# A change to a kernel

A Trainium2 kernel in Tile. Each change is traced through the code before it is run; then its result is given, and at the end why.

## The inputs

From the reference program:

~~~python
D_MODEL = 1024
BATCH = 1
SEQ = 1024
DEPTH = 1
ML_HEADS = 4
ML_DIM = 64
ML_WIDTH = ML_HEADS * ML_DIM
ML_CHUNK = 64
CONV_W = 4
DA_HEADS = 4
DA_QK_DIM = 32
DA_V_DIM = 2 * DA_QK_DIM
DA_WIDTH = DA_HEADS * DA_V_DIM
NSA_HEADS = 8
NSA_GROUPS = 2
NSA_REP = NSA_HEADS // NSA_GROUPS
NSA_DIM = 64
NSA_WIDTH = NSA_HEADS * NSA_DIM
NSA_KV = NSA_GROUPS * NSA_DIM
CMP_BLOCK = 32
CMP_STRIDE = 16
CMP_HIDDEN = 4 * NSA_DIM
SEL_BLOCK = 64
SEL_TOPK = 16
WINDOW = 512
Q_BLOCK = 128
D_MIX = ML_WIDTH + DA_WIDTH + NSA_WIDTH
D_FF = 4 * D_MODEL
EPS = 1e-6
FORCE_SCORE = 1e4
IN_SIZES = (ML_WIDTH, ML_WIDTH, ML_WIDTH, ML_WIDTH, ML_HEADS, ML_HEADS,
            2 * DA_HEADS * DA_QK_DIM, 2 * DA_HEADS * DA_QK_DIM, DA_WIDTH,
            NSA_WIDTH, NSA_KV, NSA_KV, NSA_KV, NSA_KV, NSA_KV, NSA_KV, 3 * NSA_HEADS)
IN_COLS = sum(IN_SIZES)
kernel_name = 'hybrid_mlstm_diffattn_nsa_block'
F32 = jnp.float32
_drawn_inputs = setup_inputs
def setup_inputs(seed: int = 0) -> dict:
    key = jax.random.key(seed)
    ks = jax.random.split(key, 18)
    def nrm(k, shape, scale):
        return jax.random.normal(k, shape, F32) * scale
    x = nrm(ks[0], (BATCH, SEQ, D_MODEL), 1.0)
    norm1 = 1.0 + nrm(ks[1], (DEPTH, D_MODEL), 0.02)
    w_in = nrm(ks[2], (DEPTH, D_MODEL, IN_COLS), D_MODEL ** -0.5)
    ml_conv = nrm(ks[3], (DEPTH, CONV_W, 2 * ML_WIDTH), CONV_W ** -0.5)
    ig_bias = nrm(ks[4], (DEPTH, ML_HEADS), 0.1)
    fg_bias = jnp.linspace(3.0, 6.0, ML_HEADS, dtype=F32)[None, :] + nrm(ks[5], (DEPTH, ML_HEADS), 0.01)
    ml_gate_bias = jnp.concatenate([ig_bias, fg_bias], axis=-1)
    ml_norm = 1.0 + nrm(ks[6], (DEPTH, ML_WIDTH), 0.02)
    da_lambda = nrm(ks[7], (DEPTH, 4, DA_QK_DIM), 0.1)
    da_norm = 1.0 + nrm(ks[8], (DEPTH, DA_WIDTH), 0.02)
    nsa_pe = nrm(ks[9], (DEPTH, 2, CMP_BLOCK, NSA_DIM), 0.1)
    nsa_w1 = nrm(ks[10], (DEPTH, 2, CMP_BLOCK * NSA_DIM, CMP_HIDDEN), (CMP_BLOCK * NSA_DIM) ** -0.5)
    nsa_w2 = nrm(ks[11], (DEPTH, 2, CMP_HIDDEN, NSA_DIM), CMP_HIDDEN ** -0.5)
    w_out = nrm(ks[12], (DEPTH, D_MIX, D_MODEL), D_MIX ** -0.5)
    norm2 = 1.0 + nrm(ks[13], (DEPTH, D_MODEL), 0.02)
    w_ff1 = nrm(ks[14], (DEPTH, D_MODEL, D_FF), D_MODEL ** -0.5)
    w_ff2 = nrm(ks[15], (DEPTH, D_FF, D_MODEL), D_FF ** -0.5)
    final_norm = 1.0 + nrm(ks[16], (D_MODEL,), 0.02)
    return {'x': x, 'norm1': norm1, 'w_in': w_in, 'ml_conv': ml_conv, 'ml_gate_bias': ml_gate_bias,
            'ml_norm': ml_norm, 'da_lambda': da_lambda, 'da_norm': da_norm, 'nsa_pe': nsa_pe,
            'nsa_w1': nsa_w1, 'nsa_w2': nsa_w2, 'w_out': w_out, 'norm2': norm2,
            'w_ff1': w_ff1, 'w_ff2': w_ff2, 'final_norm': final_norm}
def setup_inputs(seed=0):
    import zlib
    import numpy as np
    out = dict(_drawn_inputs(seed))
    spreads = {}
    factors = {'ml_norm': 83.631,
     'da_norm': 110.864,
     'nsa_pe': 38.638,
     'norm2': 12.252,
     'final_norm': 23.56,
     'nsa_w1': 3.465,
     'nsa_w2': 2.956}
    for name, (base, spread) in spreads.items():
        noise = np.random.default_rng([zlib.crc32(name.encode()), seed]).standard_normal(out[name].shape)
        drawn = base * np.exp(spread * noise) if base else spread * noise
        out[name] = jnp.asarray(drawn.astype(out[name].dtype))
    for name, factor in factors.items():
        out[name] = (out[name] * factor).astype(out[name].dtype)
    return out
~~~

## The kernel

This version passes the check below. Parts that the changes do not touch are left out, as marked.

~~~python
import math
from contextlib import ExitStack
import concourse.bass as bass
import concourse.tile as tile
from concourse import mybir
from concourse._compat import with_exitstack
F32 = mybir.dt.float32
F32R = mybir.dt.float32r
BF16 = mybir.dt.bfloat16
AF = mybir.ActivationFunctionType
ALU = mybir.AluOpType
AX = mybir.AxisListType
PSUM = bass.MemoryType.PSUM
P = 128
S = 1024
D = 1024
NT = S // P
KT = D // P
DFF = 4096
EPS = 1e-6
NEG = -1e30
LAM_INIT = 0.8 - 0.6 * math.exp(-0.3 * 0)
C_MLQ, C_MLK, C_MLV, C_MLO, C_MLI = 0, 256, 512, 768, 1024
C_DAQ, C_DAK, C_DAV = 1032, 1288, 1544
C_NSQ, C_KC, C_VC, C_KS, C_VS, C_KW, C_VW, C_NSG = 1800, 2312, 2440, 2568, 2696, 2824, 2952, 3080
def f32(ap):
    return ap.bitcast(F32)
# ... lines 28 to 48 left out
):
# ... lines 50 to 56 left out
    def rows_bc(src, n, off=0):
        return bass.AP(tensor=src.tensor, offset=src.offset + off, ap=[[0, P], [1, n]])
    const = ctx.enter_context(tc.tile_pool(name="const", bufs=1))
    sm = ctx.enter_context(tc.tile_pool(name="sm", bufs=3))
    up = ctx.enter_context(tc.tile_pool(name="up", bufs=32))
    mm = ctx.enter_context(tc.tile_pool(name="mm", bufs=6, space=PSUM))
    dr = ctx.enter_context(tc.tile_pool(name="dr", bufs=1, space=bass.MemoryType.DRAM))
    mix_d = dr.tile([2, S, 512], F32, name="mix_d")
    da_d = dr.tile([2, 2, 2, P, S], F32, name="da_d")
    nq_d = dr.tile([2, 4, P, S], F32, name="nq_d")
    act_d = dr.tile([4, DFF // (2 * P), P, 2, 512], F32, name="act_d")
    x2_d = dr.tile([S, D], F32, name="x2_d")
    UW = 1056
    def unit(name, shape=(P, 1024), dt=F32):
        v = up.tile([P, UW], dt, tag="u", name=name)[:, 0:math.prod(shape[1:])]
        return v.rearrange("p (a b) -> p a b", a=shape[1]) if len(shape) == 3 else v
    groups = {}
    turns = {}
    def bank(name, shape=(P, 512), tag="d"):
        ids = groups[tag]
        turns[tag] = turns.get(tag, -1) + 1
        i = ids[turns[tag] % len(ids)]
        return mm.tile(list(shape), F32, tag=f"p{i}", name=name, bufs=1)
    def set_banks(**g):
        groups.clear()
        groups.update(g)
# ... lines 83 to 96 left out
    def merged(*streams):
        res = []
        def rec(c, fn):
            return c, (lambda: res.append((c, fn)))
        merge(*[([rec(c, fn) for c, fn in st], w) for st, w in streams])
        return res
    def small(name, n, dt=F32, p=P, bufs=None):
        return sm.tile([p, n], dt, tag=name, name=name, bufs=bufs)
    def hi_lo(src, hi, lo, scale=1.0, eng=nc.vector):
        nc.scalar.activation(hi, src, AF.Copy, scale=scale)
        if scale == 1.0:
            eng.tensor_tensor(lo, src, f32(hi), op=ALU.subtract)
        else:
            nc.vector.scalar_tensor_tensor(lo, src, scale, f32(hi), op0=ALU.mult, op1=ALU.subtract)
    ident = const.tile([P, P], F32, name="ident")
# ... lines 112 to 114 left out
    identb = const.tile([P, P], BF16, name="identb")
    nc.vector.tensor_copy(identb, ident)
    mhalf = const.tile([P, 32], F32, name="mhalf")
    nc.vector.memset(mhalf, -0.5)
    sg0 = const.tile([P, 1], F32, name="sg0")
    tc.keep_in_program_order(nc.scalar.activation(sg0, mhalf[:, 0:1], AF.Sigmoid))
    def rstd_of(name, ss, n, width):
        v = small(name + "_v", n)
        nc.vector.tensor_scalar(v, ss, 1.0 / width, EPS, op0=ALU.mult, op1=ALU.add)
        r = small(name + "_r", n)
        nc.gpsimd.tensor_tensor(r, v, mhalf[:, :n], op=ALU.pow)
        return r
    def norm_pre(name, xt, g_bc, t):
        junk = unit(f"{name}_j{t}")
        ss = small("n_ss", 1)
        nc.scalar.activation(junk, xt, AF.Square, accum_out=ss)
        r = rstd_of("n", ss, 1, D)
        nc.vector.scalar_tensor_tensor(junk, xt, r[:, 0:1], g_bc, op0=ALU.mult, op1=ALU.mult)
        return junk
    def norm_post(name, xs, dst_hi, dst_lo, t):
        h, tt = t // 4, t % 4
        for z in range(2):
            pt = bank(f"{name}_pt{t}_{z}", (P, 4, P))
            for k in range(4):
                kt = 4 * z + k
                nc.tensor.transpose(pt[:, k, :], xs[:, kt * P:(kt + 1) * P], ident)
            his, los = ([d[h][2 * z + u][:, :, tt * P:(tt + 1) * P] for u in range(2)] for d in (dst_hi, dst_lo))
            for u in range(2):
                nc.scalar.copy(his[u], pt[:, 2 * u:2 * u + 2, :])
            for u in range(2):
                nc.vector.tensor_tensor(los[u], pt[:, 2 * u:2 * u + 2, :], f32(his[u]), op=ALU.subtract)
    def T_tiles(name):
        return [[unit(f"{name}{h}_{q}", (P, 2, 512), F32R) for q in range(4)] for h in range(2)]
# ... lines 148 to 150 left out
    xts = []
    def pin_load(dst, src):
        tc.keep_in_program_order(nc.sync.dma_start(dst, src))
    def load_x(t):
        xt = unit(f"x{t}")
        pin_load(xt, x[t * P:(t + 1) * P, :])
        xts.append(xt)
    load_x(0)
    pin_load(g1, rows_bc(norm1, D))
    def T_mov(tiles, kt, h):
        return tiles[h][kt // 2][:, kt % 2, :]
    def T_stat(tiles, kt, t):
        tt = t % 4
        return tiles[t // 4][kt // 2][:, kt % 2, tt * P:(tt + 1) * P]
    NA = 264
    o_sb = [unit(f"o{i}", (P, 4, 256)) for i in range(2)]
    dav, vsw = [], []
    gif = const.tile([P, NT, 8], F32, name="gif")
    gns = const.tile([P, NT, 24], F32, name="gns")
    wstk = ExitStack()
    wT = wstk.enter_context(tc.tile_pool(name="wT", bufs=2))
    mlstk = ExitStack()
    mlp = mlstk.enter_context(tc.tile_pool(name="mlp", bufs=2, side="right"))
    vaug = mlp.tile([P, NT, 4, 65], F32, name="vaug", bufs=1)
    nc.gpsimd.memset(vaug[:, :, :, 64:65], 1.0)
    gb = const.tile([P, 8], F32, name="gb")
    wg = mlp.tile([P, KT, 24], F32, name="wg", bufs=1)
# ... lines 178 to 180 left out
        def load():
            st["raw"] = [unit(f"{name}_raw{q}", (P, 4, NA)) for q in range(2)]
            for q in range(2):
                o = 0
                for c0, c in cols:
                    pin_load(st["raw"][q][:, :, o:o + c], w_in_r[:, 4 * q:4 * q + 4, c0:c0 + c])
                    o += c
        def split():
            st["w"] = [], []
            for q in range(2):
                wh = unit(f"{name}_hi{q}", (P, 4, NA), F32R)
                wl = unit(f"{name}_lo{q}", (P, 4, NA), F32R)
                hi_lo(st["raw"][q][:, :, 0:n], wh[:, :, 0:n], wl[:, :, 0:n], eng=nc.gpsimd if name == "pA" and q == 0 else nc.vector)
                if g0 is not None:
                    hi_lo(wg[:, 4 * q:4 * q + 4, g0:g0 + 8], wh[:, :, n:n + 8], wl[:, :, n:n + 8])
                st["w"][0].append(wh)
                st["w"][1].append(wl)
        def tok(t):
            wh, wl = st["w"]
            pt = bank(f"{name}_p{t}")
            i = 0
            for a, b in ((hTh, wh), (hTl, wh), (hTh, wl)):
                for kt in range(KT):
                    nc.tensor.matmul(pt[:, :NA], T_stat(a, kt, t), b[kt // 4][:, kt % 4, :], start=(i == 0), stop=(i == 23))
                    i += 1
            evac(t, pt)
        return [(0.1, load), (0.1, split)] + [(2.7, lambda t=t: tok(t)) for t in range(NT)]
    def evA(t, pt):
        nc.scalar.activation(o_sb[t // 4][:, t % 4, :], pt[:, 0:256], AF.Sigmoid)
        nc.vector.tensor_tensor(gif[:, t, :], pt[:, 256:264], gb, op=ALU.add)
    def evB(t, pt):
        nc.scalar.copy(vaug[:, t, :, 0:64], pt[:, :256].rearrange("p (h d) -> p h d", h=4))
        nc.vector.tensor_copy(gns[:, t, 0:8], pt[:, 256:264])
    def evC(t, pt):
        if t % 4 == 0:
            dav.append(unit(f"dav{t // 4}", (P, 4, 256)))
        nc.scalar.copy(dav[t // 4][:, t % 4, :], pt[:, :256])
        nc.vector.tensor_copy(gns[:, t, 8:16], pt[:, 256:264])
    def evD(t, pt):
        if t % 4 == 0:
            vsw.append(unit(f"vsw{t // 4}", (P, 4, 256)))
        nc.scalar.copy(vsw[t // 4][:, t % 4, 0:128], pt[:, 0:128])
        nc.vector.tensor_copy(vsw[t // 4][:, t % 4, 128:256], pt[:, 128:256])
        nc.vector.tensor_copy(gns[:, t, 16:24], pt[:, 256:264])
        if t == NT - 1:
            nc.scalar.activation(gns, gns, AF.Sigmoid)
# ... lines 227 to 235 left out
    def warm(n):
        for _ in range(n):
            tc.keep_in_program_order(nc.tensor.matmul(warm_ps, identb, identb[:, None, :].to_broadcast([P, 4, P]),
                                                      start=True, stop=True))
# ... lines 240 to 256 left out
    def proj_T(name, c0, evac):
        st = {}
        def load():
            st["raw"] = wT.tile([P, KT, P], F32, tag="raw", name=f"{name}_raw", bufs=2)
            (pin_load if name[:3] == "pml" else nc.sync.dma_start)(st["raw"], w_in_r[:, :, c0:c0 + P])
        def split():
            wh = wT.tile([P, KT, P], F32R, tag="hi", name=f"{name}_hi", bufs=2)
            wl = wT.tile([P, KT, P], F32R, tag="lo", name=f"{name}_lo", bufs=2)
            hi_lo(st["raw"], wh, wl)
            st["w"] = wh, wl
        def half(h):
            wh, wl = st["w"]
            pt = bank(f"{name}_p{h}")
            i = 0
            for kt in range(KT):
                for a, b in ((wh, hTh), (wl, hTh), (wh, hTl)):
                    nc.tensor.matmul(pt, a[:, kt, :], T_mov(b, kt, h), start=(i == 0), stop=(i == 23))
                    i += 1
            evac(h, pt)
        return [(0.1, load), (0.1, split), (5.2, lambda: half(0)), (5.2, lambda: half(1))]
    def run(tasks):
        for _, fn in tasks:
            fn()
# ... lines 280 to 296 left out
    cw = const.tile([P, 4, 4], F32, name="cw")
# ... lines 298 to 318 left out
    gml = mlp.tile([P, 256], F32, name="gml", bufs=1)
    nc.sync.dma_start(gml, rows_bc(ml_norm, 256))
    def head_norm(name, sq, y, dst, gain, n):
        nc.vector.tensor_tensor(sq, y, y, op=ALU.mult)
        ss = small(name + "_hs", n)
        nc.vector.tensor_reduce(ss, sq.rearrange("p (h d) -> p h d", h=n), axis=AX.X, op=ALU.add)
        r = rstd_of(name, ss, n, 64)
        y3 = y.rearrange("p (h d) -> p h d", h=n)
        (nc.gpsimd if name == "da" else nc.vector).tensor_tensor(y3, y3, r[:, :, None].to_broadcast([P, n, 64]), op=ALU.mult)
        nc.gpsimd.tensor_tensor(dst, y, gain, op=ALU.mult)
    tri = mlp.tile([P, P], F32, name="tri", bufs=1)
# ... lines 330 to 332 left out
    NR = NT * 4
    selr = mlp.tile([NR, NT], F32R, name="selr", bufs=1)
    sel = mlp.tile([NR, NT], F32, name="sel", bufs=1)
    nc.vector.tensor_reduce(sel, ident[0:NR, 0:NR].rearrange("p (c h) -> p c h", h=4), axis=AX.X, op=ALU.add)
    nc.vector.tensor_copy(selr, sel)
    hm = mlp.tile([NR, 4], F32, name="hm", bufs=1)
    nc.vector.tensor_reduce(hm, ident[0:NR, 0:NR].rearrange("p (c h) -> p h c", h=4), axis=AX.X, op=ALU.add)
    par = mlp.tile([NR, 2, 64], F32, name="par", bufs=1)
    nc.vector.tensor_reduce(par[:, :, 0:1], ident[0:NR, 0:NR].rearrange("p (n a) -> p a n", a=2), axis=AX.X, op=ALU.add)
    nc.vector.tensor_copy(par[:, :, 1:64], par[:, :, 0:1].to_broadcast([NR, 2, 63]))
    msk = mlp.tile([NR, 2 * NT], F32, name="msk", bufs=1)
    nc.vector.tensor_reduce(msk, ident[0:NR, 0:NR].rearrange("p (n a) -> p n a", a=2), axis=AX.X, op=ALU.add)
    def mrow(name, n=P, p=NR, dt=F32):
        return mlp.tile([p, n], dt, name=name, bufs=1)
    ipre = gif[:, :, 0:4]
    fpre = gif[:, :, 4:8]
    logf = mlp.tile([P, NT, 4], F32, name="logf", bufs=1)
    bu = mlp.tile([P, 2, NT, 4], F32, name="bu", bufs=1)
# ... lines 351 to 363 left out
    cmD = mlp.tile([NR, 2, 2, P], F32R, name="cmD", bufs=1)
    Cst = [mlp.tile([P, 2, 130], F32, name=f"Cst{i}", bufs=1) for i in range(2)]
# ... lines 366 to 368 left out
    cols = mlp.tile([P, 3, NT, 4], F32, name="cols", bufs=1)
    slast = mlp.tile([P, NT, 2], F32, name="slast", bufs=1)
    l_a = mlp.tile([P, NT, 4], F32, name="l_a", bufs=1)
    def pre_gates():
        nc.vector.tensor_scalar(l_a, fpre, -1.0, None, op0=ALU.mult)
        nc.vector.tensor_tensor(l_a, l_a, fpre, op=ALU.min)
        nc.scalar.activation(l_a, l_a, AF.Exp)
        nc.scalar.activation(l_a, l_a, AF.Ln, bias=1.0)
        nc.vector.tensor_scalar(logf, fpre, 0.0, None, op0=ALU.min)
        nc.vector.tensor_tensor(logf, logf, l_a, op=ALU.subtract)
    def pre_cumsum():
        pb_ = bank("mlb", tag="pre")
        nc.tensor.matmul(pb_[:, 0:NR], tri, logf.rearrange("p c h -> p (c h)"), start=True, stop=True)
        nc.vector.tensor_copy(bu[:, 0].rearrange("p c h -> p (c h)"), pb_[:, 0:NR])
        nc.vector.tensor_tensor(bu[:, 1], ipre, bu[:, 0], op=ALU.subtract)
    def pre_rows():
        pr = bank("mlr", tag="pre")
        nc.tensor.transpose(pr[0:NR, 0:P], bu[:, 0].rearrange("p c h -> p (c h)"), ident)
        nc.tensor.transpose(pr[0:NR, P:2 * P], bu[:, 1].rearrange("p c h -> p (c h)"), ident)
        nc.vector.tensor_copy(bT, pr[0:NR, 0:P])
        nc.vector.tensor_copy(uT, pr[0:NR, P:2 * P])
        nc.vector.tensor_tensor_scan(cmx, zrow, uT, -3.0e38, ALU.add, ALU.max)
        nc.vector.tensor_copy(gl[:, 0:1], bT[:, P - 1:P])
        nc.vector.tensor_copy(gl[:, 1:2], cmx[:, P - 1:P])
    def pre_stab():
        p1 = bank("mlp1", tag="pre")
        nc.tensor.transpose(p1[0:1, 0:NR], gl[:, 0:1], ident[0:NR, 0:NR])
        nc.tensor.transpose(p1[0:1, NR:2 * NR], gl[:, 1:2], ident[0:NR, 0:NR])
        nc.vector.tensor_copy(g1r, p1[0:1, 0:2 * NR])
        for c in range(NT - 1):
            a, b = slice(4 * c, 4 * c + 4), slice(4 * c + 4, 4 * c + 8)
            nc.vector.tensor_tensor(mrd[:, b], mp[:, a], g1r[:, NR + 4 * c:NR + 4 * c + 4], op=ALU.max)
            nc.vector.tensor_tensor(mp[:, b], f32(mrd[:, b]), g1r[:, a], op=ALU.add)
    def pre_weights():
        p2 = bank("mlp2", tag="pre")
        nc.tensor.transpose(p2[0:NR, 0:1], mp, ident[0:1, 0:1])
        nc.vector.tensor_copy(mcol[:, 0:1], p2[0:NR, 0:1])
        nc.vector.tensor_scalar(cm, cmx, mcol[:, 0:1], None, op0=ALU.max)
        nc.vector.tensor_scalar(mcol[:, 1:2], cmf[:, P - 1:P], -1.0, None, op0=ALU.mult)
        for h in range(4):
            nc.vector.tensor_scalar(cmD[:, h % 2, h // 2, :], cmf, hm[:, h:h + 1], None, op0=ALU.mult)
        nc.scalar.activation(er, cmf, AF.Exp, bias=mcol[:, 0:1], scale=-1.0)
        nc.scalar.activation(uT, uT, AF.Exp, bias=mcol[:, 1:2])
        nc.vector.tensor_tensor(bT, bT, cmf, op=ALU.add)
        nc.scalar.activation(bT, bT, AF.Exp, scale=-1.0)
    def pre_cols():
        pcol = bank("mlcol", tag="pre")
        for i, rows in enumerate((er, uT, bT)):
            nc.tensor.transpose(pcol[:, i * NR:(i + 1) * NR], rows, ident[0:NR, 0:NR])
        nc.vector.tensor_copy(cols.rearrange("p a c h -> p (a c h)"), pcol[:, 0:3 * NR])
        nc.vector.tensor_scalar(cols[:, 1], cols[:, 1], 0.125, None, op0=ALU.mult)
        nc.vector.tensor_scalar(msk, msk, er[:, P - 1:P], None, op0=ALU.mult)
        nc.tensor.matmul(pcol[:, 128:128 + 2 * NT], par.rearrange("p a m -> p (a m)"), msk, start=True, stop=True)
        nc.vector.tensor_copy(slast.rearrange("p c j -> p (c j)"), pcol[:, 128:128 + 2 * NT])
# ... lines 423 to 428 left out
    def ml_a(c):
# ... lines 430 to 436 left out
        Et = mlp.tile([P, 2, 2, P], F32, tag="E", name=f"E{c}", bufs=2)
# ... lines 438 to 442 left out
        Wt = mlp.tile([P, 2, 2, P], F32, tag="W", name=f"W{c}", bufs=2)
# ... lines 444 to 446 left out
        if c < NT - 1:
# ... lines 448 to 450 left out
            kw_ = mlp.tile([P, 4, 64], F32, tag="kw", name=f"kw{c}", bufs=2)
# ... lines 452 to 454 left out
    def ml_b(c):
# ... lines 456 to 479 left out
        num = mlp.tile([P, 4, 65], F32, tag="num", name=f"num{c}", bufs=2)
# ... lines 481 to 492 left out
        y = mlp.tile([P, 256], F32, tag="y", name=f"mly{c}", bufs=2)
# ... lines 494 to 497 left out
        head_norm("ml", mlp.tile([P, 256], F32, tag="sq", name=f"mlsq{c}", bufs=1), y, yv, gml, 4)
        nc.sync.dma_start(mix_d[0, c * P:(c + 1) * P, 0:256], yv)
    ml_tasks = [(2.0, lambda: ml_a(0))]
    for c in range(NT):
        if c + 1 < NT:
            ml_tasks.append((2.0, lambda c=c: ml_a(c + 1)))
        ml_tasks.append((2.2, lambda c=c: ml_b(c)))
    def proj_staged(nm, c0, dst, scale):
        d = {}
        def ev(h, pt):
            if h == 0:
                d["h"], d["l"] = unit(nm + "_sh", dt=F32R), unit(nm + "_sl", dt=F32R)
            hs = slice(512 * h, 512 * h + 512)
            hi_lo(pt, d["h"][:, hs], d["l"][:, hs], scale)
            if h == 1:
                nc.sync.dma_start(dst(0), f32(d["h"]))
                nc.sync.dma_start(dst(1), f32(d["l"]))
        return proj_T(nm, c0, ev)
    KH, KL = {}, {}
# ... lines 517 to 534 left out
        def ev(h, pt):
            if h == 0:
                raws[nm] = [unit(f"{nm}T{g}") for g in range(2)]
            for g in range(2):
                dst = raws[nm][g]
                r = slice(64 * g, 64 * g + 64)
                eng = nc.scalar.copy if g == 0 else nc.vector.tensor_copy
                eng(dst[0:64, 512 * h:512 * h + 512], pt[r, :])
                if h == 0:
                    eng(dst[64:128, 0:511], pt[r, 1:512])
                else:
                    eng(dst[64:128, 511:1023], pt[r, :])
        return proj_T(nm, c0, ev)
    NCB = 63
    w2c = mlp.tile([P, 2, 2, 64], F32, name="w2c", bufs=1)
    pe2 = const.tile([P, 2, 16], F32, name="pe2")
    kcs_h = const.tile([P, 2, 64], F32R, name="kcs_h")
    kcs_l = const.tile([P, 2, 64], F32R, name="kcs_l")
    vcs = const.tile([P, 2, 2, 64], F32, name="vcs")
    def cmp_setup():
        nc.sync.dma_start(w2c, nsa_w2[0].rearrange("v (k p) d -> p v k d", p=P))
        pe_raw = unit("pe_raw")[0:32, 0:P]
        nc.sync.dma_start(pe_raw, nsa_pe[0].rearrange("v (a b) d -> (v a) (b d)", b=2))
        pe_ps = bank("pe_ps", tag="pre")
        nc.tensor.transpose(pe_ps[:, 0:32], pe_raw, ident[0:32, 0:32])
        nc.vector.tensor_copy(pe2.rearrange("p a b -> p (a b)"), pe_ps[:, 0:32])
        nc.gpsimd.memset(vcs, 0.0)
    def compress(v, nm):
        st = {}
        w1v = nsa_w1[0, v].rearrange("(a p) f -> p a f", p=P)
        def part(a4):
# ... lines 566 to 575 left out
            for aa in range(4):
                a = 4 * a4 + aa
                blk = mlp.tile([P, 2 * NCB], F32, tag="blk", name=f"blk{nm}{a}", bufs=3)
# ... lines 579 to 641 left out
    mdiag = const.tile([P, P], BF16, name="mdiag")
# ... lines 643 to 645 left out
    mtail = const.tile([P, P], BF16, name="mtail")
# ... lines 647 to 649 left out
    mcmp = const.tile([P, NT, 64], BF16, name="mcmp")
# ... lines 651 to 653 left out
    ones32 = const.tile([P, 32], F32, name="ones32")
    nc.vector.memset(ones32, 1.0)
    dstk = ExitStack()
    wkd = dstk.enter_context(tc.tile_pool(name="wkd", bufs=2, side="right"))
    gda = wkd.tile([P, 256], F32, name="gda", bufs=1)
    nc.sync.dma_start(gda, rows_bc(da_norm, 256))
    nc.vector.tensor_scalar(gda, gda, 1.0 - LAM_INIT, None, op0=ALU.mult)
    def dtile(name, shape, tag, dt=F32):
        return wkd.tile(shape, dt, tag=tag, name=name, bufs={"big": 5, "hd": 3, "dq": 2}[tag])
    nlam = const.tile([P, 1], F32, name="nlam")
    def da_lam():
        lam_in = dtile("lam_in", [P, P], "hd")
        nc.sync.dma_start(lam_in, rows_bc(da_lambda, P))
        lam_p = dtile("lam_p", [P, P], "hd")
        l4 = lam_in.rearrange("p (a d) -> p a d", a=4)
        lp = lam_p[:, 0:64].rearrange("p (a d) -> p a d", a=2)
        nc.vector.tensor_tensor(lp, l4[:, 0:4:2, :], l4[:, 1:4:2, :], op=ALU.mult)
        lam_s = small("lam_s", 2, bufs=1)
        nc.vector.tensor_reduce(lam_s, lp, axis=AX.X, op=ALU.add)
        nc.scalar.activation(lam_s, lam_s, AF.Exp)
        nc.vector.tensor_tensor(nlam, lam_s[:, 1:2], lam_s[:, 0:1], op=ALU.subtract)
        nc.vector.tensor_scalar(nlam, nlam, -LAM_INIT, None, op0=ALU.add)
    dk = {}
    def da_keys(j):
        for jj in range(4):
            K = unit(f"dK{j}{jj}", dt=F32R)
            for b in range(2):
                src = da_d[1, j, b, 32 * jj:32 * jj + 32, :]
                nc.sync.dma_start(f32(K[64 * b:64 * b + 64]), bass.AP(tensor=src.tensor, offset=src.offset,
                                                                     ap=[[0, 2], [S, 32], [1, S]]))
            dk[4 * j + jj] = K
    def da_query(j, qt, st):
        Q = dtile(f"dQ{j}_{qt}", [P, 4, P], "dq", F32R)
        for i in range(4):
            src = da_d[0, j, i % 2, :, qt * P:(qt + 1) * P]
            nc.sync.dma_start(f32(Q[32 * i:32 * i + 32]), bass.AP(tensor=src.tensor, offset=src.offset,
                                                                 ap=[[S, 32], [32 * S, 4], [1, P]]))
        st["Q"] = Q
    def da_score(j, qt, hh, st):
# ... lines 693 to 698 left out
        for m in range(2):
            mp_ = 4 * j + 2 * hh + m
            Q, K = st["Q"][:, 2 * hh + m, :], dk[mp_]
# ... lines 702 to 746 left out
    def da_fin(j, qt, st):
        po = st["po"]
        oT = dtile(f"daoT{j}_{qt}", [P, P], "hd")
        nc.scalar.copy(oT, po[:, 0:P])
        nc.tensor.transpose(po[:, P:2 * P], oT, ident)
        y = dtile(f"day{j}_{qt}", [P, 3, P], "hd")
        nc.vector.tensor_tensor(y[:, 0].rearrange("p (h d) -> p h d", h=2), po[:, P:2 * P].rearrange("p (h d) -> p h d", h=2),
                                st["rden"][:, :, None].to_broadcast([P, 2, 64]), op=ALU.mult)
        head_norm("da", y[:, 1], y[:, 0], y[:, 2], gda[:, P * j:P * (j + 1)], 2)
        nc.sync.dma_start(mix_d[0, qt * P:(qt + 1) * P, 256 + P * j:256 + P * (j + 1)], y[:, 2])
# ... lines 757 to 769 left out
    x2 = {}
    wo = {}
    def wo_load(kt):
        raw = unit(f"wor{kt}")
        nc.sync.dma_start(raw, w_out_r[:, kt, :])
        hi, lo = unit(f"woh{kt}", dt=F32R), unit(f"wol{kt}", dt=F32R)
        hi_lo(raw, hi, lo, eng=nc.gpsimd if kt < 4 else nc.vector)
        wo[kt] = hi, lo
# ... lines 778 to 801 left out
    def wo_tasks(part, ts):
        return [(4.0, lambda t=t: wo_part(part, t)) for t in ts]
    def wo_loads(part):
        return [(0.5, lambda k=k: wo_load(4 * part + k)) for k in range(4)]
# ... lines 806 to 808 left out
    d0 = da_tasks(0)
    da = d0[:-8] + [(0.1, lambda: da_keys(1))] + d0[-8:] + da_tasks(1)
    CUT = 10
    merge((tq, 1.0), (da[:-CUT], 1.0))
    wstk.close()
    nstk = ExitStack()
    wkn = nstk.enter_context(tc.tile_pool(name="wkn", bufs=2))
    def ntile(name, shape, tag):
        return wkn.tile(shape, F32, tag=tag, name=name, bufs={"pt": 3, "acc": 4, "hc": 3, "ot": 2, "y": 3}[tag])
    CC = 2.0
    CB, CN = "w", 1
    ns_st = [dict() for _ in range(NT)]
    def ns_q(qt):
        st = ns_st[qt]
        st["y"] = ntile(f"yns{qt}", [P, 512], "y")
        QS = unit(f"QS{qt}", (P, 8, P), F32R)
        M2 = unit(f"M2{qt}", (P, 8, P), F32R)
        for dst, z in ((QS[0:64], 0), (QS[64:128], 1), (M2[0:64], 0)):
            src = nq_d[z, 0, :, qt * P:(qt + 1) * P]
            nc.sync.dma_start(f32(dst), bass.AP(tensor=src.tensor, offset=src.offset,
                                                ap=[[S, 64], [64 * S, 8], [1, P]]))
        st["QS"], st["M2"] = QS, M2
# ... lines 831 to 833 left out
    def ns_cmp_score(qt, i):
        st = ns_st[qt]
        if i == 0:
            st["c"] = bank(f"nsc{qt}", tag="ch")
            nc.tensor.matmul(st["c"].rearrange("p (h c) -> p h c", h=8), identb,
                             mcmp[:, qt, None, :].to_broadcast([P, 8, 64]), start=True, stop=False)
        h, z = i // 2, i % 2
        nc.tensor.matmul(st["c"][:, h * 64:(h + 1) * 64], st["QS"][:, h, :], (kcs_h, kcs_l)[z][:, h // 4, :],
                         start=False, stop=(i == 15))
    def ns_cmp(qt):
        st = ns_st[qt]
        gt = gns[:, qt, :].rearrange("p (h b) -> p h b", b=3)
        sps = st["c"]
        nmc = small("nmc", 8)
        nc.vector.tensor_reduce(nmc, sps.rearrange("p (h c) -> p h c", h=8), axis=AX.X, op=ALU.max, negate=True)
        nc.vector.tensor_scalar(nmc, nmc, 1e29, None, op0=ALU.min)
        pc = ntile(f"pc{qt}", [P, 8, 64], "hc")
# ... lines 851 to 863 left out
        py = bank(f"nscy{qt}", tag="ch")
        for j in range(4):
            nc.tensor.matmul(py[:, j * P:(j + 1) * P], pcT[:, j, :], vcs[:, j // 2].rearrange("p a d -> p (a d)"),
                             start=True, stop=True)
        nc.scalar.copy(st["y"], py)
    def ns_range(br, qt):
        k0 = 0 if br == "s" else max(0, qt - 4)
        return k0, qt + 1 - k0
    def ns_max(qt):
        st = ns_st[qt]
        tasks = []
        cs = [(0.1, lambda i=i: ns_cmp_score(qt, i)) for i in range(16)]
        for bi, br in enumerate(("s", "w")):
            k0, nk = ns_range(br, qt)
            kl = nk * P
            for pi, off in enumerate(range(0, kl, 512)):
                w = min(512, kl - off)
                nb = 512 // w
                def piece(h0, bi=bi, br=br, pi=pi, off=off, w=w, nb=nb, k0=k0, kl=kl):
# ... lines 883 to 886 left out
                    mk = []
                    if br == "w" and qt >= 4 and off == 0:
                        mk.append((0, mtail))
                    if off + w == kl:
                        mk.append((w - P, mdiag))
                    for i, h in enumerate(hs):
                        nc.tensor.matmul(m3[:, i, :], st["QS"][:, h, :], KH[br, h // 4][:, k0 * P + off:k0 * P + off + w],
                                         start=(i == 0), stop=(i == n - 1 and not mk))
                        if br == CB:
                            for _ in range(CN if w >= 256 else 0):
                                if cs:
                                    cs.pop(0)[1]()
                    for z, (c0, m) in enumerate(mk):
                        nc.tensor.matmul(m3[:, :, c0:c0 + P], identb, m[:, None, :].to_broadcast([P, n, P]),
                                         start=False, stop=(z == len(mk) - 1))
                    dst = (st["nm"] if pi == 0 else st["nm2"])[:, 8 * bi + h0:8 * bi + h0 + n]
                    nc.vector.tensor_reduce(dst, m3, axis=AX.X,
                                            op=ALU.max, negate=True)
                    if pi == 1 and h0 + n >= 8:
                        a = st["nm"][:, 8 * bi:8 * bi + 8]
                        nc.vector.tensor_tensor(a, a, st["nm2"][:, 8 * bi:8 * bi + 8], op=ALU.min)
                for h0 in range(0, 8, nb):
                    tasks.append((0.42 * w * min(nb, 8) / 1000.0 + 0.05, lambda h0=h0, f=piece: f(h0)))
        def rows():
            pt = bank(f"nsr{qt}", tag="rw")
            nc.tensor.transpose(pt[0:16, 0:P], st["nm"], ident)
            mr = small("ns_mr", P, F32R, 16, bufs=1)
            nc.vector.tensor_copy(mr, pt[0:16, 0:P])
            for bi in range(2):
                nc.sync.dma_start(f32(st["M2"][64 + bi:65 + bi, :, :]), f32(mr[8 * bi:8 * bi + 8, :]))
        tasks.append((0.15, rows))
        return [(0.05, lambda: ns_q(qt))] + tasks + [(CC + 0.05, lambda: (run(cs), ns_cmp(qt)))]
    def ns_attn(qt):
        st = ns_st[qt]
        units = [(bi, br, k) for bi, br in enumerate(("s", "w")) for k in range(ns_range(br, qt)[1])]
        tasks = []
        def score(bi, br, k):
# ... lines 924 to 926 left out
            for g in range(2):
                gs = slice(4 * g, 4 * g + 4)
                s_ = bank(f"nst{br}{qt}_{k}_{g}", tag="st")
                nc.tensor.matmul(s_, KL[br, g][0:66, ks], st["M2"][0:66, gs, :], start=True, stop=False)
                nc.tensor.matmul(s_, KH[br, g][:, ks], st["QS"][:, gs, :], start=False, stop=True)
                nc.scalar.activation(pT[:, g, :], s_, AF.Exp)
            pv = pT.rearrange("p g (r q) -> p (g r) q", r=4)
            if k == nk - 1:
                nc.gpsimd.affine_select(out=pv, in_=pv, compare_op=ALU.is_ge, fill=0.0, base=0,
                                        pattern=[[0, 8], [1, P]], channel_multiplier=-1)
            if br == "w" and qt >= 4 and k == 0:
                nc.gpsimd.affine_select(out=pv, in_=pv, compare_op=ALU.is_gt, fill=0.0, base=0,
                                        pattern=[[0, 8], [-1, P]], channel_multiplier=1)
# ... lines 940 to 965 left out
        for i, u in enumerate(units):
            tasks.append((0.9, lambda u=u: score(*u)))
            if i > 0:
                tasks.append((1.1, lambda u=units[i - 1]: pv_(*u)))
        tasks.append((0.9, lambda u=units[-1]: pv_(*u)))
        return tasks
    def ns_fin(qt):
# ... lines 973 to 975 left out
        for i, (br, g) in enumerate((b, g) for b in ("s", "w") for g in range(2)):
            nc.tensor.matmul(pd[32 * i:32 * i + 32, :], ones32, st["acc", br][g], start=True, stop=True)
        dsb = ntile(f"dsb{qt}", [P, 4, P], "hc")
        nc.scalar.copy(dsb.rearrange("p r q -> p (r q)"), pd)
# ... lines 980 to 996 left out
    ORDER = list(range(NT))[::-1]
# ... lines 998 to 1003 left out
    FIN = 2
    FC = 256
    ff_first = []
    def ff_early(i):
        raw, hi, lo = (dtile(f"f1{z}0_{i}", [P, 4, FC], "big", F32 if z == "r" else F32R) for z in "rhl")
        nc.sync.dma_start(raw, w1_r[:, 4 * i:4 * i + 4, 0:FC])
        hi_lo(raw, hi, lo)
        ff_first.append((hi, lo))
    FE = 6
    t0, t1 = [t for t in range(NT) if t not in T0], list(ORDER)
    for i, qt in enumerate(ORDER):
        cur = ns_attn(qt)
        if i > 0:
            cur.insert(min(FIN, len(cur)), (3.0, lambda q=ORDER[i - 1]: ns_fin(q)))
        if i + 1 < NT:
            cur = merged((cur, 1.0), (ns_max(ORDER[i + 1]), 1.0))
        fill = []
        fill += wo_tasks(0, [t0.pop(0) for _ in range(F0[i]) if t0])
        if not t0 and F0[i]:
            fill += wo_loads(1)
        fill += wo_tasks(1, [t1.pop(0) for _ in range(F1[i])])
        if i == FE:
            fill += [(0.5, lambda z=z: ff_early(z)) for z in range(2)]
        merge((cur, 1.0), ([(6.0, lambda: None)] + fill, 1.0))
    ns_fin(ORDER[-1])
    run(wo_tasks(1, t1))
# ... lines 1030 to 1034 left out
    for t in ORDER:
        xs = norm_pre("n2", x2[t], g2, t)
        nc.gpsimd.dma_start(x2_d[t * P:(t + 1) * P, :], x2[t])
        if h2h[t // 4][0] is None:
            for q in range(4):
                h2h[t // 4][q] = unit(f"h2h{t // 4}_{q}", (P, 2, 512), F32R)
# ... lines 1041 to 1044 left out
    ffp = ctx.enter_context(tc.tile_pool(name="ffp", bufs=1))
    ffq = None
    NF = DFF // FC
    rings = {"w": [5, 4, 0], "t": [2, 0, 0], "s": [4, 0, 0], "f": [0, 7, 0]}
    def ring(kind, name, shape, dt=F32):
        r = rings[kind]
        i = r[2] % (r[0] if ffq is None else r[0] + r[1])
        r[2] += 1
        return (ffp if i < r[0] else ffq).tile(list(shape), dt, tag=f"{kind}{i}", name=name, bufs=1)
    def ff_load(c):
        raws = []
        for i in range(2):
            r = unit(f"f1r{c}_{i}", (P, 4, FC))
            nc.sync.dma_start(r, w1_r[:, 4 * i:4 * i + 4, c * FC:(c + 1) * FC])
            raws.append(r)
        return raws
    def act_out(c, z, a):
        nc.gpsimd.dma_start(act_d[z // 2, c, :, z % 2], a)
    def act_blocks(c, a):
        (a11, a21), (a12, a22) = a
        ss = ring("t", f"as{c}", (P, 2, 512))
        nc.vector.tensor_tensor(ss[:, 0], a21, a22, op=ALU.add)
        nc.vector.tensor_tensor(a21, a11, a21, op=ALU.subtract)
        nc.vector.tensor_tensor(ss[:, 1], ss[:, 0], a11, op=ALU.subtract)
        s4 = ring("s" if ffq is None else "f", f"a4{c}", (P, 512))
        nc.vector.tensor_tensor(s4, a12, ss[:, 1], op=ALU.subtract)
        nc.gpsimd.dma_start(act_d[0, c], ss)
        act_out(c, 3, a21)
        act_out(c, 6, s4)
    ACT_AT = ((5, None), (4, 2))
    def ff1_plain(c, w):
        acts = [[None, None], [None, None]]
        for m in range(2):
            for h in (1, 0):
                pt = bank(f"ff1_{c}_{m}_{h}")
                i = 0
                for kt in range(KT):
                    wh, wl = (w[kt // 4][z][:, kt % 4, m * P:(m + 1) * P] for z in range(2))
                    for a, b in ((wh, h2h), (wl, h2h), (wh, h2l)):
                        nc.tensor.matmul(pt, a, T_mov(b, kt, h), start=(i == 0), stop=(i == 23))
                        i += 1
                r_ = ring("s" if ffq is None else "f", f"fr{c}{m}{h}", (P, 512))
                nc.scalar.activation(r_, pt, AF.Relu)
                nc.scalar.activation(r_, r_, AF.Square)
                acts[m][1 - h] = r_
                if ACT_AT[m][1 - h] is not None:
                    act_out(c, ACT_AT[m][1 - h], r_)
        act_blocks(c, acts)
    B11, B21, B12, B22 = ((h2h[h][2 * z:2 * z + 2], h2l[h][2 * z:2 * z + 2]) for h in (1, 0) for z in range(2))
    T1, T2, T3, T4 = (([], []) for _ in range(4))
    def side_split(t, dst, name):
        hi, lo = unit(f"{name}h{len(dst[0])}", (P, 2, 512), F32R), unit(f"{name}l{len(dst[0])}", (P, 2, 512), F32R)
        hi_lo(t, hi, lo)
        dst[0].append(hi)
        dst[1].append(lo)
    def ff_sides(u):
        def diff(name, a, b):
            t = ring("t", f"{name}{u}", (P, 2, 512))
            nc.vector.tensor_tensor(t, f32(a[0][u]), f32(b[0][u]), op=ALU.subtract)
            nc.vector.tensor_tensor(t, t, f32(b[1][u]), op=ALU.subtract)
            nc.vector.tensor_tensor(t, t, f32(a[1][u]), op=ALU.add)
            return t
        def less(a, t):
            nc.vector.tensor_tensor(t, f32(a[0][u]), t, op=ALU.subtract)
            nc.vector.tensor_tensor(t, t, f32(a[1][u]), op=ALU.add)
        side_split(diff("T3", B22, B12), T3, "T3")
        t = diff("T1", B12, B11)
        side_split(t, T1, "T1")
        less(B22, t)
        side_split(t, T2, "T2")
        less(B21, t)
        side_split(t, T4, "T4")
    def ff_prep(c, raws):
        a11, a21 = (raws[0][:, :, m * P:(m + 1) * P] for m in range(2))
        a12, a22 = (raws[1][:, :, m * P:(m + 1) * P] for m in range(2))
        s1, s2, s3, s4 = (ring("s", f"fs{z}_{c}", (P, 4, P)) for z in range(4))
        nc.vector.tensor_tensor(s1, a21, a22, op=ALU.add)
        nc.vector.tensor_tensor(s2, s1, a11, op=ALU.subtract)
        nc.vector.tensor_tensor(s3, a11, a21, op=ALU.subtract)
        nc.vector.tensor_tensor(s4, a12, s2, op=ALU.subtract)
        res = []
        for z, src in enumerate((a11, a12, s2, s3, a22, s1, s4)):
            w = ring("w", f"fw{c}_{z}", (P, 2, 4, P), F32R)
            hi_lo(src, w[:, 0], w[:, 1])
            res.append(w)
        return res
    def ff1_fast(c, ws):
        def prod(z, b):
            pt = bank(f"ff1_{c}_{z}")
            w = ws[z]
            i = 0
            for kt in range(4):
                for x_, y_ in ((0, 0), (1, 0), (0, 1)):
                    nc.tensor.matmul(pt, w[:, x_, kt, :], b[y_][kt // 2][:, kt % 2, :], start=(i == 0), stop=(i == 11))
                    i += 1
            return pt
        def sum_(pt, s_, dst=None):
            if dst is None:
                dst = ring("f", f"fn{c}", (P, 512))
            nc.vector.tensor_tensor(dst, s_, pt, op=ALU.add)
            return dst
        a = [[None, None], [None, None]]
        def out_(m, blk, c_):
            nc.scalar.activation(c_, c_, AF.Relu)
            nc.scalar.activation(c_, c_, AF.Square)
            a[m][blk] = c_
            if ACT_AT[m][blk] is not None:
                act_out(c, ACT_AT[m][blk], c_)
        u1 = ring("f", f"fu{c}", (P, 512))
        nc.scalar.copy(u1, prod(0, B11))
        out_(0, 0, sum_(prod(1, B21), u1))
        u2 = sum_(prod(2, T2), u1)
        u3 = sum_(prod(3, T3), u2)
        out_(1, 0, sum_(prod(4, T4), u3))
        p5 = prod(5, T1)
        out_(1, 1, sum_(p5, u3, u3))
        sum_(p5, u2, u2)
        out_(0, 1, sum_(prod(6, B22), u2, u2))
        act_blocks(c, a)
    NP = 3
    w = ff_first
    for c in range(NP):
        ff1_plain(c, w)
        if c == 0:
            dstk.close()
            ffq = ctx.enter_context(tc.tile_pool(name="ffq", bufs=1, side="right"))
        raws = ff_load(c + 1)
        if c + 1 < NP:
            w = []
            for r in raws:
                hi, lo = (ring("w", f"f1{z}{c + 1}_{len(w)}", (P, 4, FC), F32R) for z in "hl")
                hi_lo(r, hi, lo)
                w.append((hi, lo))
            ff_sides(c)
    ws = ff_prep(NP, raws)
    for c in range(NP, NF):
        if c + 1 < NF:
            raws = ff_load(c + 1)
        ff1_fast(c, ws)
        if c + 1 < NF:
            ws = ff_prep(c + 1, raws)
    set_banks(d=range(8))
    w2_f = w2_r.rearrange("p (c m) n -> p c m n", m=2)
    def ff2_load(z, c):
        ar = ring("w", f"ar{z}_{c}", (P, 1024))
        if z == 3:
            nc.sync.dma_start(ar[:, 0:512], act_d[z, c, :, 0])
            nc.sync.dma_start(ar[:, 512:1024], w2_f[:, c, 1, 512:1024])
            t = [unit(f"ab{y}{c}", dt=F32R) for y in "hl"]
            hi_lo(ar, *t)
            return [[v[:, 512 * i:512 * i + 512] for v in t] for i in range(2)]
        nc.sync.dma_start(ar, act_d[z, c].rearrange("p a q -> p (a q)"))
        w = ring("w", f"wr{z}_{c}", (P, 1024))
        if z == 0:
            nc.sync.dma_start(w, w2_f[:, c, 0])
            o = ring("w", f"wo{z}_{c}", (P, 1024))
            nc.sync.dma_start(o[:, 0:512], w2_f[:, c, 1, 512:1024])
            nc.vector.tensor_tensor(w[:, 0:512], w[:, 512:1024], w[:, 0:512], op=ALU.subtract)
            nc.vector.tensor_tensor(w[:, 512:1024], o[:, 0:512], w[:, 0:512], op=ALU.subtract)
        elif z == 1:
            nc.sync.dma_start(w, w2_f[:, c, 0])
            o = ring("w", f"wo{z}_{c}", (P, 1024))
            nc.sync.dma_start(o, w2_f[:, c, 1])
            nc.vector.tensor_tensor(w, w, o, op=ALU.subtract)
            nc.vector.tensor_tensor(w[:, 0:512], w[:, 0:512], w[:, 512:1024], op=ALU.subtract)
        else:
            nc.sync.dma_start(w[:, 0:512], w2_f[:, c, 1, 0:512])
            nc.sync.dma_start(w[:, 512:1024], w2_f[:, c, 0, 0:512])
        res = []
        for src, nm in ((ar, "a"), (w, "b")):
            t = [unit(f"{nm}{z}{y}{c}", dt=F32R) for y in "hl"]
            hi_lo(src, *t)
            res.append(t)
        return res
    def ff2(z, ops, banks, first, last):
        n = 1 if z == 3 else 2
        for p in range(n):
            for t in range(4):
                i = 0
                for (a, b) in ops:
                    for y, x_ in ((0, 0), (1, 0), (0, 1)):
                        nc.tensor.matmul(banks[4 * p + t], a[y][:, 512 * p + t * P:512 * p + t * P + P],
                                         b[x_][:, 512 * p:512 * p + 512], start=first and i == 0,
                                         stop=last and i == 3 * len(ops) - 1)
                        i += 1
                if last:
                    ff2_join(z, p, t, banks[4 * p + t])
    TH = [[4 + t for t in range(4)], list(range(4))]
    C = {}
    tmp = {}
    pin = tc.keep_in_program_order
    def ff2_join(z, p, t, pt):
        c11, c12 = (x2[TH[0][t]][:, 512 * n:512 * n + 512] for n in range(2))
        c21, c22 = (x2[TH[1][t]][:, 512 * n:512 * n + 512] for n in range(2))
        def add(dst, src, op=ALU.add, eng=nc.vector):
            return eng.tensor_tensor(dst, dst, src, op=op)
        if z == 0 and p == 0:
            tmp[t] = unit(f"tmp{t}", (P, 2, 512))
            nc.scalar.copy(tmp[t][:, 0], pt)
        elif z == 0:
            v = tmp[t]
            nc.scalar.copy(v[:, 1], pt)
            add(v[:, 0], pt)
            for dst, src in ((c21, v[:, 1]), (c12, v[:, 0]), (c22, v[:, 0])):
                add(dst, src, eng=nc.gpsimd)
        elif z == 1 and p == 0:
            add(c21, pt, ALU.subtract)
        elif z == 1:
            add(c22, pt, ALU.subtract)
            add(c21, pt, ALU.subtract)
        elif z == 2 and p == 0:
            add(c11, pt)
        elif z == 2:
            v = tmp[t] = unit(f"tmq{t}")[:, 0:512]
            nc.scalar.copy(v, pt)
            add(c11, pt)
            for dst in (c12, c21, c22):
                add(dst, v, eng=nc.gpsimd)
        else:
            pin(add(c12, pt))
            fin_sq(TH[0][t], 1)
            if t > 0:
                fin_rstd(TH[0][t - 1])
                fin_out(TH[0][t - 1], *((1,) if t < 3 else (2, (0,))))
    gf = unit("gf")
    nc.sync.dma_start(gf, rows_bc(final_norm, D))
    fin_st = {}
    def fin_sq(t, n):
        ns_ = slice(512 * n, 512 * n + 512)
        if n == 0:
            fin_st[t] = unit(f"fj{t}"), small("da_nm", 2, bufs=8)
        junk, ss = fin_st[t]
        nc.scalar.activation(junk[:, ns_], x2[t][:, ns_], AF.Square, scale=1.0 / math.sqrt(D), accum_out=ss[:, n:n + 1])
    def fin_rstd(t, pin=pin):
        junk, ss = fin_st[t]
        v = small("n_v", 1)
        pin(nc.vector.scalar_tensor_tensor(v, ss[:, 0:1], EPS, ss[:, 1:2], op0=ALU.add, op1=ALU.add))
        rs = small("n_r", 1)
        nc.gpsimd.tensor_tensor(rs, v, mhalf[:, 0:1], op=ALU.pow)
        fin_st[t] = junk, rs
    def fin_out(t, parts, which=None, pin=pin):
        junk, rs = fin_st[t]
        w = D // parts
        for n in which or range(parts):
            ns_ = slice(w * n, w * n + w)
            pin(nc.vector.scalar_tensor_tensor(junk[:, ns_], x2[t][:, ns_], rs[:, 0:1], gf[:, ns_], op0=ALU.mult, op1=ALU.mult))
            nc.sync.dma_start(out[t * P:(t + 1) * P, ns_], junk[:, ns_])
    nch = DFF // FC
    groups2 = [(z, [c]) for z in range(4) for c in range(nch)]
    groups2 = groups2[:-4] + [(3, list(range(nch - 4, nch)))]
    ops = [ff2_load(*(groups2[0][0], c)) for c in groups2[0][1]]
    for t in TH[0] + TH[1]:
        x2[t] = unit(f"x2b_{t}")
    for i, (z, cs) in enumerate(groups2):
        nxt = [ff2_load(groups2[i + 1][0], c) for c in groups2[i + 1][1]] if i + 1 < len(groups2) else None
        if i == 4:
            for t in TH[0] + TH[1]:
                nc.sync.dma_start(x2[t], x2_d[t * P:(t + 1) * P, :])
        if cs[0] == 0:
            banks = [bank(f"ff2_{z}_{j}") for j in range(4 if z == 3 else 8)]
        ff2(z, ops, banks, cs[0] == 0, cs[-1] == nch - 1)
        ops = nxt
        if z == 3 and 2 <= cs[0] < 6:
            t = cs[0] - 2
            fin_sq(TH[0][t], 0)
            t = TH[1][t]
            fin_sq(t, 0)
            fin_sq(t, 1)
            fin_rstd(t, pin=lambda ins: ins)
            fin_out(t, 1, pin=lambda ins: ins)
    l = TH[0][-1]
    fin_rstd(l)
    fin_out(TH[0][-2], 2, (1,))
    fin_out(l, 2)
_INS = ['x', 'norm1', 'w_in', 'ml_conv', 'ml_gate_bias', 'ml_norm', 'da_lambda', 'da_norm', 'nsa_pe',
        'nsa_w1', 'nsa_w2', 'w_out', 'norm2', 'w_ff1', 'w_ff2', 'final_norm']
_OUTS = [((1, 1024, 1024), 'float32')]
def kernel(**inputs):
    import numpy as _np
    import concourse.bacc as _bacc
    import concourse.tile as _tile
    from concourse import mybir as _mybir
    from concourse.bass_utils import run_bass_kernel_spmd as _run
    nc = _bacc.Bacc("TRN2", target_bir_lowering=False, num_devices=1)
    arrays, args = {}, []
    for name in _INS:
        a = _np.ascontiguousarray(inputs[name])
        arrays[f"in_{name}_dram"] = a
        args.append(nc.dram_tensor(f"in_{name}_dram", a.shape, _mybir.dt.from_np(a.dtype), kind="ExternalInput").ap())
    for i, (shape, dtype) in enumerate(_OUTS):
        dt = _mybir.dt.from_np(_np.dtype(dtype))
        args.append(nc.dram_tensor(f"out_{i}_dram", shape, dt, kind="ExternalOutput").ap())
    with _tile.TileContext(nc) as tc:
        kernel_body(tc, *args)
    r = _run(nc, [arrays], core_ids=[0])
    return r.results[0]["out_0_dram"]
~~~

## The check

Each version is built for the chip and then run in the instruction-level simulator with its race detector on. The run must end, and the outputs must be finite and agree with the reference within bounds. A version can fail by a data race, a semaphore race, a deadlock, NaN or inf, wrong values, a read of memory that it has not written, or a refusal by the build. The simulator fills memory that was never written with NaN and refuses most reads of bytes that still belong to an earlier tile. Tile gives a tile its slot at its first write; tiles of one tag take their slots in the order in which the code first writes them, while other ready work may be reordered; a deadlock over slots is found when the kernel is built.

## Change 1, to the kernel above

~~~diff
--- before.py
+++ after.py
@@ -1060,19 +1060,19 @@
         return raws
     def act_out(c, z, a):
         nc.gpsimd.dma_start(act_d[z // 2, c, :, z % 2], a)
-    def act_blocks(c, a):
+    def act_blocks(c, a, plain=False):
         (a11, a21), (a12, a22) = a
-        ss = ring("t", f"as{c}", (P, 2, 512))
+        ss = ring("w" if plain else "t", f"as{c}", (P, 2, 512))
         nc.vector.tensor_tensor(ss[:, 0], a21, a22, op=ALU.add)
         nc.vector.tensor_tensor(a21, a11, a21, op=ALU.subtract)
         nc.vector.tensor_tensor(ss[:, 1], ss[:, 0], a11, op=ALU.subtract)
-        s4 = ring("s" if ffq is None else "f", f"a4{c}", (P, 512))
+        s4 = ring("w", f"a4{c}", (P, 2, 512))[:, 0] if plain else ring("f", f"a4{c}", (P, 512))
         nc.vector.tensor_tensor(s4, a12, ss[:, 1], op=ALU.subtract)
         nc.gpsimd.dma_start(act_d[0, c], ss)
         act_out(c, 3, a21)
         act_out(c, 6, s4)
     ACT_AT = ((5, None), (4, 2))
-    def ff1_plain(c, w):
+    def ff1_plain(c, w, side=()):
         acts = [[None, None], [None, None]]
         for m in range(2):
             for h in (1, 0):
@@ -1086,10 +1086,12 @@
                 r_ = ring("s" if ffq is None else "f", f"fr{c}{m}{h}", (P, 512))
                 nc.scalar.activation(r_, pt, AF.Relu)
                 nc.scalar.activation(r_, r_, AF.Square)
+                if side:
+                    side.pop(0)()
                 acts[m][1 - h] = r_
                 if ACT_AT[m][1 - h] is not None:
                     act_out(c, ACT_AT[m][1 - h], r_)
-        act_blocks(c, acts)
+        act_blocks(c, acts, True)
     B11, B21, B12, B22 = ((h2h[h][2 * z:2 * z + 2], h2l[h][2 * z:2 * z + 2]) for h in (1, 0) for z in range(2))
     T1, T2, T3, T4 = (([], []) for _ in range(4))
     def side_split(t, dst, name):
@@ -1107,13 +1109,15 @@
         def less(a, t):
             nc.vector.tensor_tensor(t, f32(a[0][u]), t, op=ALU.subtract)
             nc.vector.tensor_tensor(t, t, f32(a[1][u]), op=ALU.add)
-        side_split(diff("T3", B22, B12), T3, "T3")
-        t = diff("T1", B12, B11)
-        side_split(t, T1, "T1")
-        less(B22, t)
-        side_split(t, T2, "T2")
-        less(B21, t)
-        side_split(t, T4, "T4")
+        def first():
+            t.append(diff("T1", B12, B11))
+            side_split(t[0], T1, "T1")
+        def then(a, dst, name):
+            less(a, t[0])
+            side_split(t[0], dst, name)
+        t = []
+        return [lambda: side_split(diff("T3", B22, B12), T3, "T3"), first, lambda: then(B22, T2, "T2"),
+                lambda: then(B21, T4, "T4")]
     def ff_prep(c, raws):
         a11, a21 = (raws[0][:, :, m * P:(m + 1) * P] for m in range(2))
         a12, a22 = (raws[1][:, :, m * P:(m + 1) * P] for m in range(2))
@@ -1164,7 +1168,7 @@
     NP = 3
     w = ff_first
     for c in range(NP):
-        ff1_plain(c, w)
+        ff1_plain(c, w, ff_sides(c - 1) if c else ())
         if c == 0:
             dstk.close()
             ffq = ctx.enter_context(tc.tile_pool(name="ffq", bufs=1, side="right"))
@@ -1175,7 +1179,6 @@
                 hi, lo = (ring("w", f"f1{z}{c + 1}_{len(w)}", (P, 4, FC), F32R) for z in "hl")
                 hi_lo(r, hi, lo)
                 w.append((hi, lo))
-            ff_sides(c)
     ws = ff_prep(NP, raws)
     for c in range(NP, NF):
         if c + 1 < NF:
@@ -1297,15 +1300,14 @@
         x2[t] = unit(f"x2b_{t}")
     for i, (z, cs) in enumerate(groups2):
         nxt = [ff2_load(groups2[i + 1][0], c) for c in groups2[i + 1][1]] if i + 1 < len(groups2) else None
-        if i == 4:
-            for t in TH[0] + TH[1]:
-                nc.sync.dma_start(x2[t], x2_d[t * P:(t + 1) * P, :])
+        if 5 <= i < 5 + NT:
+            nc.sync.dma_start(x2[i - 5], x2_d[(i - 5) * P:(i - 4) * P, :])
         if cs[0] == 0:
             banks = [bank(f"ff2_{z}_{j}") for j in range(4 if z == 3 else 8)]
         ff2(z, ops, banks, cs[0] == 0, cs[-1] == nch - 1)
         ops = nxt
-        if z == 3 and 2 <= cs[0] < 6:
-            t = cs[0] - 2
+        if z == 3 and 6 <= cs[0] < 10:
+            t = cs[0] - 6
             fin_sq(TH[0][t], 0)
             t = TH[1][t]
             fin_sq(t, 0)
~~~

### Trace

**Step 1, the diff in order.**
1. `act_blocks(c, a, plain=False)`: for plain chunks, `ss` moves from ring "t" to ring "w" and `s4` from "s"/"f" to a half view of a "w" tile. Fast chunks keep "t" and "f".
2. `ff1_plain(c, w, side=())` runs one side task after each of its four relu/square pairs and calls `act_blocks(..., True)`.
3. `ff_sides(u)` returns four closures, three of which share a list `t`.
4. The `NP` loop passes `ff_sides(c - 1) if c else ()` and loses `ff_sides(c)`.
5. Loads of `x2_d` into `x2` move from one burst at i == 4 to one tile each at i = 5..12.
6. The early final norm moves from cs[0] = 2..5 to 6..9.

**Step 2, ring "w" by hand.** `rings["w"]` is [5, 4, 0]: modulus 5 until `ffq` exists, then 9.
- c = 0: `ff_first` comes from `dtile`, so the counter starts at 0. `as0` takes w0 and `a40` takes w1, both in `ffp`. The counter is 2.
- `ffq` opens. The split for c = 1 takes counts 2..5: w2, w3, w4 and w5, the last in `ffq`.
- c = 1: `as1` takes w6 and `a41` takes w7. The split for c = 2 takes counts 8..11: w8, w0, w1, w2.
- c = 2: `as2` takes count 12 = w3, and `a42` takes w4. `ff_prep(3)` takes counts 14..20: w5, w6, w7, w8, w0, w1, w2.
- `ff_prep(4)` takes counts 21..27: w3 to w8, then w0.

Could a new tile need a slot whose old reader comes later? w2 at count 11 held `f1h1_0`, read by the matmuls of `ff1_plain(1)`, already written in the code. w0 and w1 wait for the chunk 0 DMAs on `nc.gpsimd`, also earlier. w3 at count 12 held a chunk 1 weight, likewise earlier. `ff_prep(3)` over w8, w0, w1, w2 follows `ff1_plain(2)`. Each wait points backwards, so the ring has no cycle; the cost is some overlap.

**Step 3, sizes and the half view.** Every "w" tile is 1024 four-byte elements: `(P, 4, FC)` with FC = 256, `(P, 2, 4, P)`, `(P, 1024)` in `ff2_load`, and now `(P, 2, 512)`. The slot stays 4 KiB and no tag is added: s0..s3, t0, t1 and f0..f6 are all still used. `a4` as `(P, 2, 512)[:, 0]` is a contiguous `[P, 512]` view. Its second half stays unwritten; is it read? `act_out(c, 6, s4)` sends only the view, and the subtract writes only the view. No unwritten byte is touched. `ss` has both halves written before `act_d[0, c]` receives it.

**Step 4, rings "s", "f", "t".** Chunk 0 uses s0..s3 for its four `r_` tiles, with no fifth. Chunk 1 uses f0..f3; chunk 2 uses f4, f5, f6, f0. That f0 held `fr100` (acts[0][0], `a11`), whose readers are the DMA to index 5 and two subtracts in `act_blocks(1)`, all earlier.

Chunk 3 takes f1 (`fu`), f2, f3, f4, f5, then f6 (`a4`). Six of seven tiles are alive within a chunk, so none recycles a tile of its own chunk. Ring "t": `ff_sides(0)` gives T3 t0 and T1 t1. `ff_sides(1)` repeats that, and `as3` takes t0. T1's tile stays in t1 through `first` and both `then` calls; no other "t" allocation falls between them.

**Step 5, the closures.** `t = []` is bound after the `def`s but before any call, so `first` and `then` find it. `diff` has its own local `t`, and `less` takes it as a parameter. Order is T3, T1, T2, T4, as before: T2 = B22 − T1, then T4 = B21 − T2 in place. The DVE write in `less` follows the reads of `side_split`'s `hi_lo` (ScalarE and DVE); the engines run apart, but Tile records that WAR on `t[0]`. Four pops meet four (m, h) trips, so no task is lost. For c = 0 the tuple is falsy, so `pop` is not reached. T lists are appended u = 0 in chunk 1 and u = 1 in chunk 2, all before `ff1_fast(3)`, and `b[y_][kt // 2]` finds both.

**Step 6, unit slots (32) in the first phase.** First-write order was f1r1 (2), sides 0 (8), f1r2 (2), sides 1 (8), f1r3 (2). Now sides 0 sits inside `ff1_plain(1)`, before `ff_load(2)`, and sides 1 inside `ff1_plain(2)`, before `ff_load(3)`. The order is identical.

Count at the tightest place: h2h and h2l 16, sides 0 8, sides 1 8, total 32. That needs f1r2 released, which its `hi_lo` before `ff1_plain(2)` does. Does that `hi_lo` wait on anything later? Only on w8, w0, w1, w2 of step 2. So sides 1 can finish while `ff1_plain(2)` still holds all of h2. f1r3 then needs B12's four units (`h2h[0][0:2]`, `h2l[0][0:2]`). `ff1_fast` reads only B11, B21, B22 and the T's, so B12 goes free after `ff1_plain(2)` and sides 1, all earlier in the code. 12 + 16 + 2 raws fits, with two more to spare for the next load.

**Step 7, engine queues inside the plain chunk.** The side's ScalarE copies sit between one square and the next relu. They wait for DVE differences over h2 tiles that are already written. Nothing there waits for a later matmul, so the matmul's bank is released. PSUM banks and matmul flags do not change.

**Step 8, the x2 reload.** i = 5 loads `x2[0]` from rows 0..127, i = 8 loads `x2[3]`, and i = 12 loads `x2[7]` from rows 896..1023. Destination index and rows agree. Who reads first? `ff2_join` runs only when `last`, i.e. cs[-1] == 15, which for z = 0 is i = 15. All eight loads are issued before it, and Tile orders the DMA before the adds. Part of `ff2_join` is marked as possibly left out, but its printed branches show only this use.

The `unit()` calls come in order 4..7, 0..3 and the first writes in order 0..7. Slots come at the first write, so nothing precedes its turn. Live units in this phase: about 8 for two operand groups, up to 8 x2 and gf, then 4 tmp, below 32.

**Step 9, the moved final norm.** For z = 3, groups are [0]..[11] and [12..15], so cs[0] = 6..9 all exist and t = 0..3. `fin_sq(TH[0][t], 0)` reads columns 0..511, c11, complete after z = 2. TH[1] rows, c21 and c22, are also last altered at z = 2. The z = 3 join alters only c12, read by `fin_sq(.., 1)` after the add.

`fin_st` for TH[0] is set at n == 0 before the join in the last group. "da_nm" has 8 buffers for 8 tiles. Units late: x2 8, fj 8, gf 1, the last group 8, two prior single groups 4: 29, plus 4 `tmq` released by earlier gpsimd adds. Even while a load waits, it waits on earlier releases; the pinned `fin_rstd` calls come after these.

**Step 10, weighing.** No place led to a failure. The riskiest new access is the "w" reuse at w0..w2 and w3, w4, closed by the order of `ff1_plain(c, w, ...)` ahead of the next `ring("w", ...)`. The 32-unit fit comes next, closed by `hi_lo(r, hi, lo)` before sides 1. The remaining doubt is the left-out lines and the scheduler's use of full rings. The forecast is a pass.

Verdict before the run: it passes the check (chance of passing: 88 in 100).

### Result

The version passed the check. It also gave the right result on a Trainium2 chip.

## Why change 1 passed

A near version deadlocked:

~~~text
DeadlockException: Deadlock detected!
Tile f1r2_0_8305 (needed by I-8306, InstDMACopy from kernel.py::1058) is waiting for a slot of tag 'u' of pool 'up' (bufs=32); all of that tag's slots are held by T1h0_8054, T1h1_8222, T1l0_8055, T1l1_8223, T2h0_8088, T2h1_8256, T2l0_8089, T2l1_8257, T3h0_8017, T3h1_8185, T3l0_8018, T3l1_8186, T4h0_8123, T4h1_8291, T4l0_8124, T4l1_8292, h2h0_0_7874, h2h0_1_7876, h2h0_2_7878, h2h0_3_7880, h2h1_0_7758, h2h1_1_7760, h2h1_2_7762, h2h1_3_7764, h2l0_0_7875, h2l0_1_7877, h2l0_2_7879, h2l0_3_7881, h2l1_0_7759, h2l1_1_7761, h2l1_2_7763, h2l1_3_7765.
[cut]
~~~

From that version to this one:

~~~diff
--- before.py
+++ after.py
@@ -1169,5 +1169,5 @@
     w = ff_first
     for c in range(NP):
-        ff1_plain(c, w, ff_sides(c) if c < 2 else ())
+        ff1_plain(c, w, ff_sides(c - 1) if c else ())
         if c == 0:
             dstk.close()
~~~

The tightest place is tag `u`, with 32 slots, between chunks 1 and 2. `h2h` and `h2l` hold 16. Each `ff_sides` call adds 8, since T1 to T4 each take an h and an l unit.

In the passing version `ff1_plain(c, w, ff_sides(c - 1) if c else ())` runs sides 0 in chunk 1 and sides 1 in chunk 2. So `ff_load(c + 1)` at c = 1 writes the two f1r2 tiles with 16 + 8 held: 26 in use. `hi_lo(r, hi, lo)` then frees them before sides 1 needs its 8.

The near version passed `ff_sides(c) if c < 2 else ()`, so sides 0 and 1 were both written before `ff_load(2)`. Its message names f1r2_0 waiting for a slot and lists 32 holders: all sixteen T tiles and all sixteen h2 tiles. By the code, `ff1_plain(2)` still has to read h2 with weights made from f1r2, and `ff1_fast` reads the T tiles, so no release comes without f1r2. The message gives the full tag and the holders; the cycle follows from the code order. The rule is that a tag's tiles are first written in code order, each needing a free slot.

The near version was stopped at the build; the passing one was also right on a chip.

The trace in hindsight. Step 6 decided it: it counted 16 + 8 + 8 = 32 and saw that f1r2 must be written and released before sides 1, which is exactly what the near version breaks. A first false detail is in step 4: "That f0 held `fr100`". The loop is `for h in (1, 0)`, so f0 held `fr101`, which is the tile stored at acts[0][0]; its readers are as stated, so nothing changes. The "w" counts of step 2 recount correctly. The result settles the doubt about scheduling with full rings. A second is in step 8: no part of `ff2_join` is marked as left out, since the listing prints it whole; its branches show only the stated use, so nothing changes there either.

To carry over. When side work that fills a shared tag is moved across a load that takes its slots from the same tag, count the held tiles at that load's first write and check that some release does not depend on the load itself.
